# A change to a kernel

A Trainium2 kernel in Tile. Each change is traced through the code before it is run; then its result is given, and at the end why.

## The inputs

From the reference program:

~~~python
D_MODEL = 1024
BATCH = 1
SEQ = 512
DEPTH = 2
BLOCK = 128
EPS = 1e-6
ROPE_BASE = 10000.0
MLA_HEADS = 8
MLA_NOPE = 64
MLA_ROPE = 32
MLA_V = 64
MLA_Q_RANK = 384
MLA_KV_RANK = 256
SB_HEADS = 8
SB_DIM = 64
RET_HEADS = 8
RET_DK = 64
RET_DV = 64
BRANCH_WIDTH = 512
N_BRANCH = 3
D_FF = 4 * D_MODEL
IN_SIZES = (MLA_Q_RANK, MLA_KV_RANK, MLA_ROPE,
            SB_HEADS * SB_DIM, SB_HEADS * SB_DIM, SB_HEADS * SB_DIM,
            RET_HEADS * RET_DK, RET_HEADS * RET_DK, RET_HEADS * RET_DV, RET_HEADS * RET_DV,
            N_BRANCH * D_MODEL)
D_IN = sum(IN_SIZES)
kernel_name = "hybrid_mla_stickbreak_retention_gated"
_drawn_inputs = setup_inputs
def setup_inputs(seed: int = 0) -> dict:
    key = jax.random.key(seed)
    ks = jax.random.split(key, 16)
    f32 = jnp.float32
    def dense(k, shape, fan_in):
        return jax.random.normal(k, shape, f32) * fan_in ** -0.5
    def gain(k, shape):
        return 1.0 + 0.02 * jax.random.normal(k, shape, f32)
    x = jax.random.normal(ks[0], (BATCH, SEQ, D_MODEL), f32)
    offset = jax.random.randint(ks[1], (BATCH, 1), 0, 1024, dtype=jnp.int32)
    positions = offset + jnp.arange(SEQ, dtype=jnp.int32)[None, :]
    return {
        "x": x,
        "positions": positions,
        "norm_mix_g": gain(ks[2], (DEPTH, D_MODEL)),
        "w_in": dense(ks[3], (DEPTH, D_MODEL, D_IN), D_MODEL),
        "mla_q_norm_g": gain(ks[4], (DEPTH, MLA_Q_RANK)),
        "mla_w_uq": dense(ks[5], (DEPTH, MLA_Q_RANK, MLA_HEADS * (MLA_NOPE + MLA_ROPE)), MLA_Q_RANK),
        "mla_kv_norm_g": gain(ks[6], (DEPTH, MLA_KV_RANK)),
        "mla_w_ukv": dense(ks[7], (DEPTH, MLA_KV_RANK, MLA_HEADS * (MLA_NOPE + MLA_V)), MLA_KV_RANK),
        "ret_norm_g": gain(ks[8], (DEPTH, RET_HEADS * RET_DV)),
        "w_branch": dense(ks[9], (DEPTH, N_BRANCH, BRANCH_WIDTH, D_MODEL), BRANCH_WIDTH),
        "w_out": dense(ks[10], (DEPTH, D_MODEL, D_MODEL), D_MODEL),
        "norm_mlp_g": gain(ks[11], (DEPTH, D_MODEL)),
        "w_up": dense(ks[12], (DEPTH, D_MODEL, D_FF), D_MODEL),
        "w_down": dense(ks[13], (DEPTH, D_FF, D_MODEL), D_FF),
        "final_norm_g": gain(ks[14], (D_MODEL,)),
    }
def setup_inputs(seed=0):
    import zlib
    import numpy as np
    out = dict(_drawn_inputs(seed))
    spreads = {}
    factors = {'mla_q_norm_g': 8.0, 'mla_kv_norm_g': 8.0, 'ret_norm_g': 7.434, 'final_norm_g': 2.861}
    for name, (base, spread) in spreads.items():
        noise = np.random.default_rng([zlib.crc32(name.encode()), seed]).standard_normal(out[name].shape)
        drawn = base * np.exp(spread * noise) if base else spread * noise
        out[name] = __import__('jax').numpy.asarray(drawn.astype(out[name].dtype))
    for name, factor in factors.items():
        out[name] = (out[name] * factor).astype(out[name].dtype)
    return out
~~~

## The kernel

This version passes the check below. Parts that the changes do not touch are left out, as marked.

~~~python
from collections import deque
from contextlib import ExitStack
import numpy as np
import concourse.bass as bass
import concourse.tile as tile
from concourse import mybir
from concourse._compat import with_exitstack
F32 = mybir.dt.float32
R = mybir.dt.float32r
I32 = mybir.dt.int32
AF = mybir.ActivationFunctionType
ALU = mybir.AluOpType
AX = mybir.AxisListType
P = 128
D = 1024
S = 512
DEPTH = 2
EPS = 1e-6
NT = S // P
KD = D // P
DFF = 4096
HEADS = 8
PAIRS = HEADS // 2
# ... lines 24 to 31 left out
K_ZETA = K_XI + PAIRS * P
K_CD = K_ZETA + HEADS
K_FREQ = K_CD + PAIRS
K_END = K_FREQ + 32
G_MIX, G_MLP, G_CQ, G_CKV, G_RET, G_FIN, G_END = 0, 16, 32, 38, 42, 50, 58
# ... lines 37 to 81 stand in the diff
            hi = self.his[s][:, : nk * w].rearrange("p (k c) -> p k c", c=w)
            lo = self.los[s][:, : nk * w].rearrange("p (k c) -> p k c", c=w)
            self.last = (nc.scalar.copy(hi, src).ins, nc.vector.tensor_sub(lo, src, hi.bitcast(F32)).ins)
        elif form == "kv":
            hi = self.his[s][:, : nk * w].rearrange("p (k c) -> p k c", c=w)
            lo = self.los[s][:, : nk * w].rearrange("p (k c) -> p k c", c=w)
            for k in range(nk):
                a = src[:, k].rearrange("p (h s d) -> p h s d", s=2, d=64)
                b = hi[:, k].rearrange("p (s h d) -> p h s d", s=2, d=64)
                nc.scalar.copy(b, a)
                nc.vector.tensor_sub(lo[:, k].rearrange("p (s h d) -> p h s d", s=2, d=64), a, b.bitcast(F32))
        else:
            w = 128
            hi = self.his[s][:, : nk * w].rearrange("p (k c) -> p k c", c=w)
            lo = self.los[s][:, : nk * w].rearrange("p (k c) -> p k c", c=w)
            if form == 0:
                parts = [(0, 0, 96), (96, 80, 16), (112, 64, 16)]
            else:
                parts = [(64, 0, 64), (0, 64, 32), (32, 80, 16), (48, 64, 16)]
            for dst, at, n in parts:
                nc.scalar.copy(hi[:, :, dst : dst + n], src[:, :, at : at + n])
            for dst, at, n in parts:
# ... lines 104 to 114 stand in the diff
    def take(self, n=1):
        while self.n_split < self.n_take + n:
            self.split()
        got = list(range(self.n_take, self.n_take + n))
        self.n_take += n
        self.pump()
        return got, [self.views[u] for u in got]
    def done(self, got):
        for u in got:
            del self.views[u]
            self.free.append(self.slot.pop(u))
@with_exitstack
def trunk_kernel(
# ... lines 128 to 138 left out
    w_down: bass.AP,
    consts: bass.AP,
    out: bass.AP,
):
    nc = tc.nc
    sb = ctx.enter_context(tc.tile_pool(name="sb", bufs=1))
    psum = ctx.enter_context(tc.tile_pool(name="psum", bufs=1, space=bass.MemoryType.PSUM))
# ... lines 146 to 152 stand in the diff
        i = slots.popleft()
        t = sb.tile([P, 512], dtype, name=f"slot{i}", tag=f"slot{i}")
        owner[id(t)] = (i, t)
        return t
    def get2():
        return get(R), get(R)
    def put(*ts):
        for t in ts:
# ... lines 161 to 168 stand in the diff
    W = Weights(nc, raws, his, los, ahead=2)
    zt = deque(psum.tile([P, 2, 512], F32, name=f"z{i}", tag=f"z{i}") for i in range(2))
    tt = deque(psum.tile([P, 512], F32, name=f"t{i}", tag=f"t{i}") for i in range(2))
    dt = deque(psum.tile([P, 512], F32, name=f"d{i}", tag=f"d{i}")[:, :] for i in range(2))
    spare = [z[:, e] for z in zt for e in range(2)]
    def rot(q):
        t = q.popleft()
        q.append(t)
        return t
    phase = {"set": None, "first": None, "all": []}
    order = mybir.DependencyInfo(mybir.DependencyClass.NoSync, mybir.DependencyReason.DATA)
    def use_set(name):
# ... lines 181 to 183 left out
        for i in phase["all"]:
            tc.add_manual_dep(pre, i.name, order, reason="table set")
        phase.update(set=name, first=pre, all=[])
    def table(out, in_, func, **kw):
        i = nc.scalar.activation(out, in_, func, **kw).ins
        tc.add_manual_dep(i, phase["first"].name, order, reason="table set")
# ... lines 190 to 196 stand in the diff
        later.append((clock["t"] + delay, fn))
    def run_later():
        while later and later[0][0] <= clock["t"]:
            later.popleft()[1]()
    def flush():
# ... lines 202 to 224 stand in the diff
            a = live[0]
            if a[3] is not None:
                if isinstance(a[3], str):
                    if a[3] not in ready:
                        return
# ... lines 230 to 233 left out
            except StopIteration:
                live.popleft()
                if live:
                    live[0][1] = max(live[0][1], clock["t"])
    def finish():
        flush()
        while live:
# ... lines 241 to 244 left out
    def drive(dense):
        for y in dense:
# ... lines 247 to 254 left out
            W.pump()
            advance()
    def planes(ap, k):
        return ap.rearrange("(k p) c -> p k c", p=P)
    def plan_T(ap, width=256):
        v = planes(ap, 0)
        nk, cols = v.shape[1], v.shape[2]
        for c in range(0, cols, width):
            w = min(width, cols - c)
            step = 1024 // nk
            W.chunk([(v[:, :, c : c + w], 0)], nk, w, [(0, nk, a, a + min(step, w - a), None) for a in range(0, w, step)])
    def plan_N(ap, width=256):
        v = planes(ap, 0)
        nk, cols = v.shape[1], v.shape[2]
        for c in range(0, cols, width):
            W.chunk([(v[:, :, c : c + width], 0)], nk, width, [(0, nk // 2, 0, width, None), (nk // 2, nk, 0, width, None)])
    def plan_wide(ap):
# ... lines 272 to 277 stand in the diff
            plan_T(wi[:, C_SBQ : C_SBQ + 256], 128 if l == 0 else 256)
            plan_T(wi[:, C_SBK : C_SBK + 256])
            plan_N(wi[:, C_SBV : C_SBV + 256])
            v = planes(wi[:, C_SBV + 256 : C_SBV + 512], 0)
            kp = planes(wi[:, C_KPE : C_KPE + 32], 0)
            W.chunk([(v[:, 0:6], 0), (kp[:, 0:6], 256)], 6, 288, [(0, 3, 0, 288, None), (3, 6, 0, 288, None)])
            W.chunk([(v[:, 6:8], 0), (kp[:, 6:8], 256)], 2, 288, [(0, 2, 0, 288, None)])
# ... lines 285 to 289 left out
            uq = planes(mla_w_uq[l], 0)
            ukv = planes(mla_w_ukv[l], 0)
            def plan_uq(h0):
                W.chunk([(uq[:, :, h0 * 96 : h0 * 96 + 384], 0)], 3, 384, [(0, 3, 96 * e, 96 * e + 96, e % 2) for e in range(4)])
            def plan_ukv(i):
                W.chunk([(ukv[:, :, i * 512 : i * 512 + 512], 0)], 2, 512, [(0, 2, 0, 512, "kv")])
# ... lines 296 to 299 left out
            def plan_gates(n):
                for m in range(0, KD, GATE_RUN[n]):
                    w = GATE_RUN[n] * P
                    plan_T(wi[:, C_GATE + n * D + m * P : C_GATE + n * D + m * P + w])
                    plan_T(w_branch[l, n][:, m * P : m * P + w])
            plan_gates(1)
            plan_wide(wi[:, C_RQ : C_RQ + 512])
            plan_wide(wi[:, C_RK : C_RK + 512])
            plan_gates(0)
            plan_gates(2)
# ... lines 310 to 316 stand in the diff
    causal = buf("causal", [P, P])
    decay = buf("decay", [P, 2, PAIRS * P])
    xi = buf("xi", [P, PAIRS, P])
    zeta = buf("zeta", [P, HEADS])
    cdec = buf("cdec", [P, PAIRS])
    freq = buf("freq", [P, 32])
    gain = buf("gain", [P, G_END])
    rhalf = buf("rhalf", [P, DEPTH * 4])
    ones = buf("ones", [P, 1])
    mhalf = buf("mhalf", [P, HEADS])
    cos = buf("cos", [P, NT, 32])
    sin = buf("sin", [P, NT, 32])
    base = buf("base", [P, NT, 64])
    rcos = buf("rcos", [P, NT, 32])
    rsin = buf("rsin", [P, NT, 32])
    rstd_b = buf("rstd_b", [P, S])
    rkv_b = buf("rkv_b", [P, S])
    small = deque(buf(f"small{i}", [P, HEADS]) for i in range(10))
# ... lines 335 to 341 left out
    def to_rstd(ms, n, width, power=-0.5):
        a = tiny()
        nc.vector.tensor_scalar(a[:, :width], ms, 1.0 / n, EPS, op0=ALU.mult, op1=ALU.add)
        r = tiny()
        nc.gpsimd.tensor_tensor(r[:, :width], a[:, :width], mhalf[:, :width], op=ALU.pow)
        return r
    def token_sums(parts, n=NT):
        ps = rot(tt)
        for t in range(n):
            for i, a in enumerate(parts):
                nc.tensor.matmul(
                    ps[:, t : t + 1], a[:, t * P : (t + 1) * P], ones, start=(i == 0), stop=(i == len(parts) - 1)
                )
        return ps[:, :n]
    def row_sums(ps, sq):
        nc.tensor.matmul(ps, ones.to_broadcast([P, P]), sq, start=True, stop=True)
    def spread_to(ps, r, n=NT):
# ... lines 359 to 362 left out
    def spread(r, dst):
        ps = rot(tt)
        spread_to(ps, r)
        nc.vector.tensor_copy(dst, ps)
    def split_to(hi, lo, src, g=None):
        if g is None:
            nc.scalar.copy(hi, src)
            nc.vector.tensor_sub(lo, src, hi.bitcast(F32))
        else:
            nc.scalar.activation(hi, src, AF.Copy, scale=g)
            nc.vector.scalar_tensor_tensor(lo, in0=src, scalar=g, in1=hi.bitcast(F32), op0=ALU.mult, op1=ALU.subtract)
# ... lines 374 to 393 left out
    X = [(xh[k], xl[k]) for k in range(KD)]
    class Later:
        def __init__(self, parts, n, cols=slice(0, S)):
# ... lines 397 to 403 left out
    def tile_T(xs, evac):
        got, [(hi, lo)] = W.take()
        ps = dense_psum()
        nk = len(xs)
        yield from mm_T(ps, [hi[:, k] for k in range(nk)], [lo[:, k] for k in range(nk)], xs)
        W.done(got)
        evacuate(ps, lambda: evac(ps))
    def tiles_N(n_units, evac):
        got, vs = W.take(n_units)
# ... lines 413 to 420 left out
    def tiles_wide(evac):
        units = []
        for half in range(2):
            ps = [None, None]
            for u in range(4):
                if half == 0:
                    units.append(W.take())
                got, [(hi, lo)] = units[u]
                for i in range(2):
                    t = 2 * half + i
                    tok = slice(t * P, (t + 1) * P)
                    if u == 0:
                        ps[i] = dense_psum()
                    for kk in range(2):
                        k = 2 * u + kk
                        h, o = X[k][0][:, tok], X[k][1][:, tok]
                        nc.tensor.matmul(ps[i], h, hi[:, kk], start=(k == 0), stop=False)
                        nc.tensor.matmul(ps[i], h, lo[:, kk], start=False, stop=False)
                        nc.tensor.matmul(ps[i], o, hi[:, kk], start=False, stop=(k == KD - 1))
                        yield 681
                    if u == 3:
# ... lines 442 to 460 stand in the diff
    def mask(z, i, m):
        d = z[:, :, i * P : (i + 1) * P]
        nc.vector.tensor_add(d, d, m.unsqueeze(1).to_broadcast([P, 2, P]))
    def transposed_A(i, a):
        for e in range(2):
            ps = rot(tt)
            for m in range(i + 1):
                j = m if e == 0 else i - m
                nc.tensor.transpose(ps[:, m * P : (m + 1) * P], a[:, e, j * P : (j + 1) * P], ident)
            put_A(i, e, ps)
    def weighted(p, v, put_y):
        ps = rot(tt)
        for j in range(NT):
            for e in range(2):
                h = 2 * p + e
                nc.tensor.matmul(
# ... lines 477 to 481 left out
                    skip_group_check=True,
                )
        put_y(ps)
    def pairs_pipeline(first, second, last, need):
        units = [(p, i) for p in range(PAIRS) for i in range(NT)]
        n = len(units) + 2
        held = {}
# ... lines 489 to 501 left out
    def stick_breaking(qT, kT, v, yb):
# ... lines 503 to 523 left out
        def last(p):
# ... lines 525 to 529 left out
        def need(p):
            return f"sb{p}"
        yield from pairs_pipeline(first, transposed_A, last, need)
    def latent(qT, kT, v, ya):
        def first(p, i):
# ... lines 535 to 542 left out
            nc.vector.tensor_reduce(m[:, 0:2], z[:, :, :N], axis=AX.X, op=ALU.max, negate=True)
# ... lines 544 to 547 left out
            nc.vector.reciprocal(r[:, 0:2], s[:, 0:2])
# ... lines 549 to 551 left out
        def last(p):
            for h in (2 * p, 2 * p + 1):
                put(qT.pop(h), kT.pop(h))
            ya[p] = get2()
            weighted(p, v, lambda ps: split_to(*ya[p], ps))
            if p == PAIRS - 1:
                put(*v)
        def need(p):
# ... lines 560 to 566 stand in the diff
        def tput(*ts):
            for t in ts:
                if id(t) in owner:
                    put(t)
                else:
                    temps.append(t)
        def transposes(t):
            c = st[t]
            c["q"], c["k"], c["x"] = tget(), tget(), tget()
            ps = rot(tt)
            for p in range(PAIRS):
                nc.tensor.transpose(ps[:, p * P : (p + 1) * P], rq[t][:, p * P : (p + 1) * P], ident)
            nc.scalar.copy(c["q"], ps)
            if t:
                nc.vector.tensor_mul(c["x"], ps, xi.rearrange("p a c -> p (a c)"))
            ps = rot(tt)
            for p in range(PAIRS):
                nc.tensor.transpose(ps[:, p * P : (p + 1) * P], rk[t][:, p * P : (p + 1) * P], ident)
# ... lines 585 to 605 left out
        def outputs(t):
# ... lines 607 to 620 left out
            if t < NT - 1:
# ... lines 622 to 632 left out
                for e in range(2):
# ... lines 634 to 637 left out
                    add = ps[r, :256].rearrange("p (a d) -> p a d", a=PAIRS)
# ... lines 639 to 683 left out
        for t in range(NT):
# ... lines 685 to 687 left out
            if t:
                steps.append((store, t - 1))
            steps.append((outputs, t))
            steps.append((norms, t))
        steps.append((store, NT - 1))
        states = [get(), get()]
# ... lines 694 to 696 left out
        for i, (step, t) in enumerate(steps):
            yield (i + 1) / len(steps)
            step(t)
        put(*states)
    def setup():
        plan()
        xs = [get() for _ in range(KD)]
        nc.scalar.dma_start(gain, gains)
        for k in range(KD):
# ... lines 706 to 712 stand in the diff
        nc.gpsimd.dma_start(freq, consts[:, K_FREQ : K_FREQ + 32])
        nc.gpsimd.dma_start(strict, consts[:, K_STRICT : K_STRICT + P])
        nc.gpsimd.dma_start(causal, consts[:, K_CAUSAL : K_CAUSAL + P])
        nc.gpsimd.dma_start(decay.rearrange("p e c -> p (e c)"), consts[:, K_DEC : K_DEC + 1024])
        nc.gpsimd.dma_start(xi.rearrange("p a c -> p (a c)"), consts[:, K_XI : K_XI + 512])
# ... lines 718 to 721 left out
        for k in range(KD):
            split_to(xh[k], xl[k], xs[k], gain[:, G_MIX + k : G_MIX + k + 1])
        nc.scalar.activation(rhalf, gain[:, G_RET : G_RET + 8], AF.Copy, scale=0.5)
        box = {}
        def stat_first():
            for k in range(KD):
                i = nc.scalar.activation(xs[k], xs[k], AF.Square).ins
                tc.add_manual_dep(i, W.last[0].name, order, reason="after the first products' operands")
# ... lines 730 to 733 left out
        def tables():
# ... lines 735 to 737 left out
            tc.add_manual_dep(i, W.last[1].name, order, reason="after the first products' operands")
# ... lines 739 to 748 left out
            parts = []
# ... lines 750 to 754 left out
            src = ang
            for c in parts:
                nc.vector.scalar_tensor_tensor(r, in0=n, scalar=-c, in1=src, op0=ALU.mult, op1=ALU.add)
                src = r
# ... lines 759 to 770 left out
    def layer(l, box):
        held = {}
        def token_scale():
            r = box.pop("next")
            keep = held["rstd"] = buf(f"rstd_{l}", [P, NT])
# ... lines 776 to 786 left out
        def put_q(p):
            def go(ps):
                f, a, b, la, lb = get(), get(R), get(R), get(R), get(R)
                nc.vector.scalar_tensor_tensor(f, in0=ps, scalar=0.125, in1=rstd_b, op0=ALU.mult, op1=ALU.mult)
                for t, lo, r, o in ((a, la, slice(0, 64), slice(64, 128)), (b, lb, slice(64, 128), slice(0, 64))):
                    nc.scalar.copy(t[r], f[r])
                    nc.vector.tensor_sub(lo[r], f[r], t[r].bitcast(F32))
                    nc.vector.tensor_sub(lo[o], f[r], t[r].bitcast(F32))
                    nc.scalar.copy(t[o], f[r])
                put(f)
                sq[p] = (a, b, la, lb)
            return go
        def put_k(p):
            def go(ps):
                f, a, b = get(), get(R), get(R)
                nc.vector.tensor_mul(f, ps, rstd_b)
                for t, r, o in ((a, slice(0, 64), slice(64, 128)), (b, slice(64, 128), slice(0, 64))):
                    nc.scalar.copy(t[r], f[r])
                    nc.vector.tensor_sub(t[o], f[r], t[r].bitcast(F32))
                put(f)
                sk[p] = (a, b)
                ready.add(f"sb{p}")
            return go
# ... lines 810 to 815 stand in the diff
            yield from tile_T(X, put_k(p))
        yield from tiles_N(2, lambda ps, t: scaled_copy(sv[t][:, 0:256], ps[:, 0:256], t))
        def put_v2(ps, t):
            scaled_copy(sv[t][:, 256:512], ps[:, 0:256], t)
            scaled_copy(kpe[:, t], ps[:, 256:288], t)
        yield from tiles_N(3, put_v2)
        krot = get()
        def rotate_kpe():
            x1, x2 = kpe[:, :, 0:16], kpe[:, :, 16:32]
            c, s = cos[:, :, ::2], sin[:, :, ::2]
            tmp = get()
# ... lines 827 to 842 left out
            def go():
                ps = rot(tt)
                for t in range(NT):
                    nc.tensor.transpose(ps[:, t * P : (t + 1) * P], tmp[:, t * P : (t + 1) * P], ident)
                nc.scalar.copy(krot, ps)
                put(tmp)
# ... lines 849 to 858 left out
        def put_c(i):
            q = i < 3
            def go(ps):
                raw = get()
                hi, lo = get2()
                g = G_CQ + l * 3 + i if q else G_CKV + l * 2 + i - 3
                split_to(hi, lo, ps, gain[:, g : g + 1])
                nc.scalar.activation(raw, ps, AF.Square)
                cs[i] = (hi, lo)
                key = "q" if q else "kv"
                if key not in ssum:
                    ssum[key] = raw
                else:
                    nc.vector.tensor_add(ssum[key], ssum[key], raw)
                    put(raw)
                if i in (2, 4):
                    defer(lambda: stat_c(key, 384 if q else 256), 1500)
            return go
        tabs = {}
        def stat_c(key, n):
# ... lines 879 to 888 left out
            keep = held["r" + key] = buf(f"r{key}_{l}", [P, NT])
# ... lines 890 to 909 left out
        for dst in (rv, rg):
# ... lines 911 to 914 left out
        def put_mq(h):
            def go(ps):
                mq[h] = get()
                nc.vector.tensor_mul(mq[h], ps, tabs[h % 2])
                if h % 2:
                    ready.add(f"mla{h // 2}")
            return go
        def ukv(i):
            got, [(hi, lo)] = W.take()
            def put_mk(p):
                def go(ps):
                    for h, r in ((2 * p, slice(0, 64)), (2 * p + 1, slice(64, 128))):
                        o = slice(64, 128) if h % 2 == 0 else slice(0, 64)
                        mk[h] = get()
                        nc.vector.tensor_mul(mk[h][r], ps[r], rkv_b[r])
                        nc.scalar.copy(mk[h][o], krot[o])
# ... lines 931 to 970 left out
        def gates(n, ys, first, last):
            zs = []
            for m in range(0, KD, GATE_RUN[n]):
# ... lines 974 to 978 left out
                def put_branch(mm):
                    def go(ps):
                        z = zs.pop(0)
                        nc.vector.scalar_tensor_tensor(z, in0=z, scalar=1.0, in1=ps, op0=ALU.add, op1=ALU.mult)
                        if first:
                            merged[mm] = z
                        else:
                            nc.vector.tensor_add(merged[mm], merged[mm], z)
                            put(z)
                        if last:
                            hi, lo = get2()
                            nc.scalar.activation(hi, merged[mm], AF.Copy, scale=0.5)
                            nc.vector.scalar_tensor_tensor(
                                lo, in0=merged[mm], scalar=0.5, in1=hi.bitcast(F32), op0=ALU.mult, op1=ALU.subtract
                            )
                            put(merged[mm])
                            merged[mm] = (hi, lo)
# ... lines 996 to 1020 left out
        def put_rot(dst):
            def go(ps, t):
                A, B = get(), get()
                v = "p (h s f) -> p h s f"
                src, o, Av, Bv = (a.rearrange(v, h=HEADS, s=2) for a in (ps, dst[t], A, B))
                cv = rcos[:, t].unsqueeze(1).unsqueeze(1).to_broadcast([P, HEADS, 2, 32])
                sn = rsin[:, t].unsqueeze(1).unsqueeze(1).to_broadcast([P, HEADS, 2, 32])
                nc.vector.tensor_mul(Av, src, cv)
                nc.vector.tensor_mul(Bv, src, sn)
                nc.vector.tensor_sub(o[:, :, 0], Av[:, :, 0], Bv[:, :, 1])
                nc.vector.tensor_add(o[:, :, 1], Av[:, :, 1], Bv[:, :, 0])
                put(A, B)
            return go
        for dst in (rq, rk):
            yield from tiles_wide(put_rot(dst))
        defer(lambda: ready.add("ret"))
        yield ("finish",)
        yc = {p: get2() for p in range(PAIRS)}
        yield ("start", retention(l, rq, rk, rv, rg, yc), 44000)
        yield from gates(0, ya, False, False)
        yield ("finish",)
        ready.discard("ret")
        for p in range(PAIRS):
            ready.discard(f"sb{p}")
# ... lines 1045 to 1050 stand in the diff
                nc.gpsimd.dma_start(xm[k], x_dram[l][k])
        yield from gates(2, yc, False, True)
        defer(lambda: free_y(yc))
        defer(reload)
        stats = {}
        def new_x(m, g):
            q = get()
            nc.scalar.activation(q, xm[m], AF.Square)
            split_to(xh[m], xl[m], xm[m], gain[:, g + m : g + m + 1])
            if "s" not in stats:
                stats["s"] = q
            else:
                nc.vector.tensor_add(stats["s"], stats["s"], q)
                put(q)
        def put_out(m):
            def go(ps):
                nc.vector.tensor_add(xm[m], xm[m], ps)
                new_x(m, G_MLP + l * KD)
            return go
        M = Later(merged, KD)
        for m in range(KD):
            yield from tile_T(M, put_out(m))
        def free_M():
            for hi, lo in merged.values():
# ... lines 1075 to 1086 stand in the diff
            def go(ps):
                hi, lo = get2()
                h = get()
                nc.scalar.activation(h, ps, AF.Relu)
                nc.vector.tensor_mul(h, h, h)
                split_to(hi, lo, h)
                put(h)
                hid[m] = (hi, lo)
            return go
        def put_down(m, final):
            def go(ps):
                t = get()
                nc.vector.tensor_mul(t, ps, rstd2_b)
                nc.vector.tensor_add(xm[m], xm[m], t)
                put(t)
                if final:
                    new_x(m, G_MIX + (l + 1) * KD)
                    nc.gpsimd.dma_start(x_dram[l + 1][m], xm[m])
                    put(xm.pop(m))
            return go
        def put_last(m, c):
            def go(ps):
                q = get()
                v = xm[m][:, c]
                nc.vector.tensor_mul(q[:, :256], ps[:, :256], rstd2_b[:, c])
                nc.vector.tensor_add(v, v, q[:, :256])
                nc.scalar.activation(q[:, :256], v, AF.Square)
                nc.scalar.activation(v, v, AF.Copy, scale=gain[:, G_FIN + m : G_FIN + m + 1])
                if m == KD - 1:
                    stats["t"] = q
                elif "s" not in stats:
                    stats["s"] = q
                else:
                    nc.vector.tensor_add(stats["s"][:, :256], stats["s"][:, :256], q[:, :256])
                    put(q)
            return go
        def output(c):
            s, t = stats.pop("s"), stats.pop("t")
            r = to_rstd(token_sums([s, t], 2), D, 2)
            ps = rot(tt)
            spread_to(ps, r, 2)
            for m in range(KD):
# ... lines 1129 to 1135 stand in the diff
                for hf in range(2):
                    c = slice(hf * 256, hf * 256 + 256)
                    for m in range(KD):
                        yield from tile_T(Later(hid, KD, c), put_last(m, c))
                    defer(lambda c=c: output(c))
                return
            for m in range(KD):
                yield from tile_T(Later(hid, KD), put_down(m, g == 3))
            def free_h(hs):
                for hi, lo in hs:
                    put(hi, lo)
            hs = [hid.pop(k) for k in range(KD)]
            defer(lambda hs=hs: free_h(hs))
        def stat_next():
            box["next"] = to_rstd(token_sums([stats["s"]]), D, NT)
            put(stats.pop("s"))
        defer(stat_next, 3500)
# ... lines 1153 to 1182 left out
_OUTS = [((1024, 512), "float32")]
# ... lines 1184 to 1191 left out
def kernel(**inputs):
# ... lines 1193 to 1199 left out
    for name, a in _layout({n: inputs[n] for n in _INS}).items():
        arrays[f"in_{name}_dram"] = a
        args.append(nc.dram_tensor(f"in_{name}_dram", a.shape, _mybir.dt.from_np(a.dtype), kind="ExternalInput").ap())
    for i, (shape, dtype) in enumerate(_OUTS):
        dt = _mybir.dt.from_np(_np.dtype(dtype))
        args.append(nc.dram_tensor(f"out_{i}_dram", shape, dt, kind="ExternalOutput").ap())
# ... lines 1206 to 1208 left out
    got = tuple(r.results[0][f"out_{i}_dram"] for i in range(len(_OUTS)))
    return _np.ascontiguousarray(got[0].T)[None]
~~~

## The check

Each version is built for the chip and then run in the instruction-level simulator with its race detector on. The run must end, and the outputs must be finite and agree with the reference within bounds. A version can fail by a data race, a semaphore race, a deadlock, NaN or inf, wrong values, a read of memory that it has not written, or a refusal by the build. The simulator fills memory that was never written with NaN and refuses most reads of bytes that still belong to an earlier tile. Tile gives a tile its slot at its first write; tiles of one tag take their slots in the order in which the code first writes them, while other ready work may be reordered; a deadlock over slots is found when the kernel is built.

## Change 1, to the kernel above

~~~diff
--- before.py
+++ after.py
@@ -37,45 +37,99 @@
 class Weights:
     def __init__(self, nc, raws, his, los, ahead):
         self.nc = nc
-        self.raws = raws
         self.his = his
         self.los = los
         self.ahead = ahead
         self.chunks = []
         self.units = []
-        self.n_dma = 0
+        self.queues = {"c": deque(), "p": deque()}
+        self.pools = {"c": deque(raws), "p": deque()}
+        self.retired = []
+        self.bufs = {}
         self.n_split = 0
         self.n_take = 0
         self.free = deque(range(len(his)))
         self.slot = {}
         self.left = []
+        self.views = {}
     def chunk(self, srcs, k, cols, units):
         c = len(self.chunks)
         self.chunks.append((srcs, k, cols))
         self.left.append(len(units))
+        self.queues["c"].append(c)
         for u in units:
             self.units.append((c, u))
+    def block(self, kind, srcs):
+        c = len(self.chunks)
+        self.chunks.append((srcs, 4, 512))
+        self.left.append(None)
+        self.queues[kind].append(c)
+        return c
+    def product(self, fn, last):
+        self.units.append((None, (fn, last)))
     def raw(self, c):
         _, k, cols = self.chunks[c]
-        return self.raws[c % len(self.raws)][:, : k * cols].rearrange("p (k c) -> p k c", c=cols)
+        return self.bufs[c][1][:, : k * cols].rearrange("p (k c) -> p k c", c=cols)
+    def part(self, c, u):
+        b = self.bufs[c][1]
+        return b[u] if isinstance(b, tuple) else b[:, u * 1024 : (u + 1) * 1024]
+    def load(self, kind):
+        c = self.queues[kind].popleft()
+        self.bufs[c] = (kind, self.pools[kind].popleft())
+        if self.left[c] is not None:
+            view = self.raw(c)
+            for src, col in self.chunks[c][0]:
+                self.nc.sync.dma_start(view[:, :, col : col + src.shape[2]], src)
+            return
+        srcs = self.chunks[c][0]
+        if len(srcs) == 1:
+            b = self.bufs[c][1]
+            if isinstance(b, tuple):
+                for u in range(2):
+                    self.nc.sync.dma_start(self.wide(b[u]), srcs[0][:, 2 * u : 2 * u + 2])
+            else:
+                self.nc.sync.dma_start(b[:, :2048].rearrange("p (k c) -> p k c", c=512), srcs[0])
+            return
+        for n, src in enumerate(srcs):
+            for u in range(2):
+                self.nc.gpsimd.dma_start(
+                    self.wide(self.part(c, u)),
+                    src[:, 2 * u : 2 * u + 2],
+                    **({"accum_op": ALU.add} if n else {}),
+                )
+    @staticmethod
+    def wide(a):
+        return a.rearrange("p (k c) -> p k c", c=512)
     def dma(self):
-        c = self.n_dma
-        if c >= len(self.chunks):
+        self.load("c")
+    def feed(self):
+        for kind in ("c", "p"):
+            while self.queues[kind] and self.pools[kind]:
+                self.load(kind)
+    def release(self, c):
+        kind, b = self.bufs.pop(c)
+        if any(b is r for r in self.retired):
             return
-        self.n_dma += 1
-        view = self.raw(c)
-        for src, col in self.chunks[c][0]:
-            self.nc.sync.dma_start(view[:, :, col : col + src.shape[2]], src)
-    def start(self):
-        for _ in range(len(self.raws)):
-            self.dma()
+        self.pools[kind].append(b)
+        self.feed()
     def split(self):
         nc = self.nc
         u = self.n_split
-        c, (k0, k1, c0, c1, form) = self.units[u]
+        c, what = self.units[u]
         s = self.free.popleft()
         self.slot[u] = s
         self.n_split += 1
+        if c is None:
+            fn, last = what
+            src = fn()
+            hi, lo = self.his[s][:, :1024], self.los[s][:, :1024]
+            nc.scalar.copy(hi, src)
+            nc.vector.tensor_sub(lo, src, hi.bitcast(F32))
+            self.views[u] = (self.wide(hi), self.wide(lo))
+            if last is not None:
+                self.release(last)
+            return
+        k0, k1, c0, c1, form = what
         src = self.raw(c)[:, k0:k1, c0:c1]
         nk, w = k1 - k0, c1 - c0
         if form is None:
@@ -104,11 +158,10 @@
                 nc.vector.tensor_sub(
                     lo[:, :, dst : dst + n], src[:, :, at : at + n], hi[:, :, dst : dst + n].bitcast(F32)
                 )
-        self.views = getattr(self, "views", {})
         self.views[u] = (hi, lo)
         self.left[c] -= 1
         if self.left[c] == 0:
-            self.dma()
+            self.release(c)
     def pump(self):
         while self.free and self.n_split < min(len(self.units), self.n_take + self.ahead):
             self.split()
@@ -146,7 +199,7 @@
     dram = ctx.enter_context(tc.tile_pool(name="dram", bufs=1, space=bass.MemoryType.DRAM))
     def buf(name, shape, dt=F32):
         return sb.tile(shape, dt, name=name, tag=name)
-    N_SLOTS = 44
+    N_SLOTS = 42
     slots = deque(range(N_SLOTS))
     owner = {}
     def get(dtype=F32):
@@ -161,8 +214,21 @@
             slots.append(owner.pop(id(t))[0])
     xh = [buf(f"xh{k}", [P, S], R) for k in range(KD)]
     xl = [buf(f"xl{k}", [P, S], R) for k in range(KD)]
-    work = deque(buf(f"work{i}", [P, 2, 512]) for i in range(3))
-    aT = buf("aT", [P, 5, 512])
+    extra = buf("extra", [P, 1024])
+    work = deque()
+    hold = {}
+    def attention_buffers():
+        work.extend(buf(f"work{i}", [P, 2, 512]) for i in range(3))
+        hold["aT"] = buf("aT", [P, 5, 512])
+    def mlp_buffers():
+        work.clear()
+        a = hold["wide"] = buf("aT", [P, 2048])
+        w = [buf(f"work{i}", [P, 1024]) for i in range(3)] + [extra]
+        W.pools["c"].append(a)
+        pairs = [(w[0], w[1]), (w[2], w[3])]
+        hold["pairs"] = pairs
+        W.pools["p"].extend(pairs)
+        W.feed()
     raws = [buf(f"raw{i}", [P, 2048]) for i in range(2)]
     his = [buf(f"whi{i}", [P, 1024], R) for i in range(4)]
     los = [buf(f"wlo{i}", [P, 1024], R) for i in range(4)]
@@ -190,7 +256,7 @@
         phase["all"].append(i)
     clock = {"t": 0}
     later = deque()
-    waiting = {}
+    lent = []
     ready = set()
     live = deque()
     def defer(fn, delay=0):
@@ -202,23 +268,24 @@
         while later:
             later.popleft()[1]()
     def dense_psum():
-        t = rot(dt)
-        while waiting.get(id(t)):
+        while not dt:
             later.popleft()[1]()
-        waiting[id(t)] = True
-        return t
+        return dt.popleft()
     def lend():
-        dt.extend(spare)
+        if not lent:
+            lent.append(True)
+            dt.extend(spare)
     def reclaim():
-        while any(waiting.get(id(t)) for t in spare):
+        lent.clear()
+        while not all(any(t is q for q in dt) for t in spare):
             later.popleft()[1]()
-        for t in spare:
-            if t in dt:
-                dt.remove(t)
+        own = [t for t in dt if not any(t is q for q in spare)]
+        dt.clear()
+        dt.extend(own)
     def evacuate(ps, fn):
         def go():
             fn()
-            waiting[id(ps)] = False
+            dt.append(ps)
         defer(go)
     def advance():
         while live:
@@ -272,6 +339,30 @@
         v = planes(ap, 0)
         for k in range(0, KD, 4):
             W.chunk([(v[:, k : k + 4], 0)], 4, 512, [(0, 2, 0, 512, None), (2, 4, 0, 512, None)])
+    def plan_strassen(ap):
+        v = planes(ap, 0)
+        w11, w12, w21, w22 = (v[:, 4 * i : 4 * i + 4, 512 * j : 512 * j + 512] for i in range(2) for j in range(2))
+        b11 = W.block("c", [w11])
+        s3 = W.block("p", [w12, w22])
+        s1 = W.block("p", [w11, w12])
+        b22 = W.block("c", [w22])
+        b21 = W.block("c", [w21])
+        def add(dst, a, b, u):
+            d = W.part(dst, u)
+            nc.vector.tensor_add(d, W.part(a, u), W.part(b, u))
+            return d
+        def plain(c, last=True):
+            for u in range(2):
+                W.product(lambda u=u: W.part(c, u), c if u and last else None)
+        plain(b11)
+        plain(s3, False)
+        for u in range(2):
+            W.product(lambda u=u: add(s3, s1, b22, u), None)
+        for u in range(2):
+            W.product(lambda u=u: add(s3, s3, b21, u), s3 if u else None)
+        plain(s1)
+        plain(b21)
+        plain(b22)
     def plan():
         for l in range(DEPTH):
             wi = w_in[l]
@@ -310,7 +401,10 @@
             plan_T(w_out[l])
             for g in range(4):
                 plan_T(w_up[l][:, g * D : g * D + D])
-                for _ in range(2 if (l, g) == (DEPTH - 1, 3) else 1):
+                if g < 3:
+                    plan_strassen(w_down[l][g * D : g * D + D, :])
+                    continue
+                for _ in range(2 if l == DEPTH - 1 else 1):
                     plan_T(w_down[l][g * D : g * D + D, :])
     ident = buf("ident", [P, P])
     strict = buf("strict", [P, P])
@@ -442,19 +536,20 @@
                         evacuate(ps[i], lambda t=t, q=ps[i]: evac(q, t))
                 if half == 1:
                     W.done(got)
-    flatA = aT.rearrange("p r c -> p (r c)")
     def put_A(i, e, ps):
+        aT = hold["aT"]
         if e == 0:
             dst = aT[:, 0 : i + 1, i * P : (i + 1) * P]
         else:
             a = (3 - i) * 512
-            dst = flatA[:, a : a + (i + 1) * 640].rearrange("p (m x) -> p m x", x=640)[:, :, 512:640]
+            dst = aT.rearrange("p r c -> p (r c)")[:, a : a + (i + 1) * 640].rearrange("p (m x) -> p m x", x=640)[:, :, 512:640]
         src = ps[:, : (i + 1) * P].rearrange("p (m x) -> p m x", x=P)
         if e == 0:
             nc.scalar.copy(dst, src)
         else:
             nc.vector.tensor_copy(dst, src)
     def get_A(e, j):
+        aT = hold["aT"]
         if e == 0:
             return aT[:, j, j * P :]
         return aT[:, 4 - j, : 512 - j * P]
@@ -560,7 +655,7 @@
             return f"mla{p}"
         yield from pairs_pipeline(first, transposed_A, last, need)
     def retention(l, rq, rk, rv, rg, yc):
-        temps = deque(aT[:, r] for r in range(5))
+        temps = deque(hold["aT"][:, r] for r in range(5))
         st = [{} for _ in range(NT)]
         def tget():
             return temps.popleft() if temps else get()
@@ -706,7 +801,7 @@
             nc.sync.dma_start(xs[k], x_dram[0][k])
             if k == 0:
                 W.dma()
-        W.dma()
+        W.feed()
         posi = buf("posi", [P, NT], I32)
         nc.gpsimd.dma_start(posi, positions)
         nc.gpsimd.dma_start(ident, consts[:, K_ID : K_ID + P])
@@ -810,6 +905,7 @@
         def scaled_copy(dst, ps, t):
             nc.scalar.activation(dst, ps, AF.Copy, scale=held["rstd"][:, t : t + 1])
         lend()
+        attention_buffers()
         for p in (0, 1):
             yield from tile_T(X, put_q(p))
         for p in (0, 1):
@@ -1045,6 +1141,8 @@
             ready.discard(f"mla{p}")
         free_y(ya)
         xm = {}
+        lend()
+        mlp_buffers()
         def reload():
             for k in range(KD):
                 xm[k] = get()
@@ -1075,12 +1173,15 @@
                 put(hi, lo)
         defer(free_M)
         rstd2_b = rkv_b
+        scale = {}
         def stat_mlp():
-            ps = rot(tt)
-            row_sums(ps, stats["s"])
+            keep = scale["+"] = buf(f"rmlp_{l}", [P, NT])
+            nc.vector.tensor_scalar(keep, token_sums([stats["s"]]), 1.0 / D, EPS, op0=ALU.mult, op1=ALU.add)
             put(stats.pop("s"))
-            nc.vector.tensor_scalar(rstd2_b, ps, 1.0 / D, EPS, op0=ALU.mult, op1=ALU.add)
-            nc.vector.reciprocal(rstd2_b, rstd2_b)
+            nc.vector.reciprocal(keep, keep)
+            minus = scale["-"] = buf(f"nmlp_{l}", [P, NT])
+            nc.vector.tensor_scalar_mul(minus, keep, -1.0)
+            spread(keep, rstd2_b)
         defer(stat_mlp, 3500)
         hid = {}
         def put_up(m):
@@ -1129,7 +1230,149 @@
                 nc.vector.tensor_mul(xm[m][:, c], xm[m][:, c], ps[:, :256])
                 nc.sync.dma_start(out[m * P : (m + 1) * P, c], xm[m][:, c])
             put(s, t)
+        acc = {}
+        def strassen():
+            H, parts = {}, {}
+            def put_h(m):
+                i, q, b = m // 4, m % 4 // 2, m % 2
+                def go(ps):
+                    if b == 0:
+                        for t in range(2):
+                            H[t, i, q] = get()
+                    h = get()
+                    nc.scalar.activation(h, ps, AF.Relu)
+                    for t in range(2):
+                        c = slice(t * 256, t * 256 + 256)
+                        nc.scalar.activation(H[t, i, q][:, b * 256 : b * 256 + 256], h[:, c], AF.Square)
+                    put(h)
+                return go
+            def split_part(name, src, free=True):
+                got = parts[name] = []
+                for q in range(2):
+                    hi, lo = get2()
+                    split_to(hi, lo, src[q])
+                    got.append((hi, lo))
+                if free:
+                    put(*src)
+            def block(t, i):
+                return [H[t, i, q] for q in range(2)]
+            def ready_early():
+                split_part("P1", block(0, 0), False)
+                s = [get() for _ in range(2)]
+                for q in range(2):
+                    nc.vector.tensor_sub(s[q], H[0, 0, q], H[1, 0, q])
+                split_part("P7", s)
+            def ready_sums():
+                for q in range(2):
+                    nc.vector.tensor_sub(H[1, 0, q], H[1, 1, q], H[1, 0, q])
+                    nc.vector.scalar_tensor_tensor(
+                        H[0, 0, q], in0=H[1, 0, q], scalar=-1.0, in1=H[0, 0, q], op0=ALU.mult, op1=ALU.subtract
+                    )
+                split_part("P6", block(0, 0), False)
+            def ready_s4():
+                for q in range(2):
+                    nc.vector.scalar_tensor_tensor(
+                        H[0, 0, q], in0=H[0, 1, q], scalar=-1.0, in1=H[0, 0, q], op0=ALU.mult, op1=ALU.subtract
+                    )
+                put(*block(0, 1))
+                split_part("P3", block(0, 0))
+            banks = {}
+            def take_banks(name):
+                banks[name] = [dense_psum() for _ in range(2)]
+            def product(name, bank, begin, end):
+                if begin:
+                    take_banks(bank)
+                for u in range(2):
+                    got, [(hi, lo)] = W.take()
+                    for t in range(2):
+                        c = slice(t * P, (t + 1) * P)
+                        for kk in range(2):
+                            h, o = (a.rearrange("p (k c) -> p k c", c=256)[:, kk, c] for a in parts[name][u])
+                            ps = banks[bank][t]
+                            a = u == 0 and kk == 0
+                            z = u == 1 and kk == 1
+                            nc.tensor.matmul(ps, h, hi[:, kk], start=begin and a, stop=False, skip_group_check=True)
+                            nc.tensor.matmul(ps, h, lo[:, kk], start=False, stop=False, skip_group_check=True)
+                            nc.tensor.matmul(
+                                ps, o, hi[:, kk], start=False, stop=end and z, skip_group_check=True
+                            )
+                            yield 681
+                    W.done(got)
+                for hi, lo in parts.pop(name):
+                    put(hi, lo)
+            def add_to(bank, i, j, sign):
+                def go():
+                    for t in range(2):
+                        ps = banks[bank][t]
+                        r = scale[sign][:, 2 * i + t : 2 * i + t + 1]
+                        key = (2 * i + t, j)
+                        if key not in acc:
+                            acc[key] = get()
+                            nc.scalar.activation(acc[key], ps, AF.Copy, scale=r)
+                        else:
+                            nc.vector.scalar_tensor_tensor(
+                                acc[key], in0=ps, scalar=r, in1=acc[key], op0=ALU.mult, op1=ALU.add
+                            )
+                return go
+            def give(bank):
+                def go():
+                    dt.extend(banks.pop(bank))
+                return go
+            for m in range(KD):
+                yield from tile_T(X, put_h(m))
+                if m == 3:
+                    defer(ready_early)
+            defer(ready_sums)
+            need("P1", parts)
+            yield from product("P1", "B", True, False)
+            defer(add_to("B", 0, 0, "+"))
+            yield from product("P7", "D", True, False)
+            defer(add_to("D", 1, 1, "-"))
+            defer(lambda: split_part("P4", block(1, 1)))
+            need("P6", parts)
+            yield from product("P6", "B", False, False)
+            defer(add_to("B", 1, 0, "+"))
+            defer(lambda: split_part("P5", block(1, 0)))
+            need("P4", parts)
+            yield from product("P4", "D", False, True)
+            defer(add_to("D", 1, 0, "+"))
+            defer(give("D"))
+            defer(lambda: split_part("P2", block(0, 1), False))
+            need("P5", parts)
+            yield from product("P5", "B", False, False)
+            defer(add_to("B", 1, 1, "-"))
+            defer(ready_s4)
+            need("P2", parts)
+            yield from product("P2", "A", True, True)
+            defer(add_to("A", 0, 0, "+"))
+            defer(give("A"))
+            need("P3", parts)
+            yield from product("P3", "B", False, True)
+            defer(add_to("B", 0, 1, "-"))
+            defer(give("B"))
+        def need(name, parts):
+            while name not in parts:
+                later.popleft()[1]()
+        def fold(m):
+            def go():
+                ps = rot(tt)
+                for t in range(NT):
+                    a = acc[t, m // 4][:, m % 4 * P : (m % 4 + 1) * P]
+                    nc.tensor.transpose(ps[:, t * P : (t + 1) * P], a, ident)
+                nc.vector.tensor_add(xm[m], xm[m], ps)
+                if m % 4 == 3:
+                    put(*(acc.pop((t, m // 4)) for t in range(NT)))
+            return go
         for g in range(4):
+            if g < 3:
+                if g == 2 and l < DEPTH - 1:
+                    W.retired.extend(hold["pairs"])
+                yield from strassen()
+                continue
+            for m in range(KD):
+                defer(fold(m), 3000 + 4000 * m)
+            if l < DEPTH - 1:
+                W.retired.append(hold["wide"])
             for m in range(KD):
                 yield from tile_T(X, put_up(m))
             if (l, g) == (DEPTH - 1, 3):
~~~

### Trace

1. Hunks in order.
 - `Weights`: two queues ("c", "p"), buffer pools, `block`/`product` units, accumulating gpsimd DMAs, `release`/`retired`.
 - `N_SLOTS` 44 to 42; new `extra` [P,1024]; tags `work0..2` and `aT` reallocated per phase.
 - PSUM: `dt` becomes a free list; `lend`/`reclaim`/`evacuate` rewritten.
 - `plan_strassen`: five blocks and 14 units for each `w_down` group g<3.
 - `put_A`, `get_A`, `retention` read `hold["aT"]`.
 - `W.feed()` in setup; `attention_buffers()`, `lend()`, `mlp_buffers()` in the layer.
 - `stat_mlp` builds per-token `rmlp_l`, `nmlp_l` and spreads.
 - `strassen`, `need`, `fold`, and the g loop.

2. Algebra. Write a for the hidden blocks H[t,i] and w for the weight blocks. Weight operands in unit order are w11, w12+w22, w11+w12+w22, that plus w21, w11+w12, w21, w22. The products are taken as P1, P7, P6, P4, P5, P2, P3, the same order.
 - Left operands: P1 a11; P7 a11-a21; `ready_sums` makes H[1,0]=a22-a21 and H[0,0]=-(a22-a21)-a11, used by P6; P4 a22; P5 a22-a21; P2 a12; `ready_s4` makes -a12-H[0,0] for P3.
 - This is Winograd's form with columns negated: c11=P1+P2; c21=P1+P6+P7+P4; c22=-(P1+P6+P7+P5); c12=-(P1+P6+P5+P3).
 - `add_to`: B→(0,0)+ is P1; D→(1,1)- is -P7; B→(1,0)+ is P1+P6; D→(1,0)+ is P7+P4; B→(1,1)- is P1+P6+P5; A→(0,0)+ is P2; B→(0,1)- is P1+P6+P5+P3. All four sums match.

3. Indices. `put_h(5)`: i=1, q=0, b=1; H[t,1,0][:, 256:512] holds plane 5, tokens 256t..256t+255. In `product`, unit u and kk select `parts[name][u]` plane kk, and `hi[:, kk]` is weight plane 2u+kk of the block. The planes agree. Output is [128,512] fp32, one 2 KiB bank. The scale column `2*i+t` is the token tile. The hidden layer lacks rstd, and relu squared carries rstd², which `keep` is (reciprocal without a root).

4. Can a bank be read too late? `add_to("B",0,0)` is deferred after P1 and must be traced before P6 adds. `need("P6")` may already be satisfied by `ready_sums`, so it does not force it. P7 lies between, with eight yields of 681. The queue head then has no future time: `stat_mlp`'s 3500 lies before all eight up tiles, and the folds are queued only after g=2. The exact clock lines of `drive` are left out, but `run_later` tests `later[0][0] <= clock["t"]` and a zero delay meets it. Before P4, `need("P4")` pops the split queued behind `add_to("D",1,1)`. P5 is forced behind `add_to("B",1,0)`, and P3 behind `add_to("B",1,1)`.

5. Written bits. Bank B: P1's first matmul has start, and P7 uses other banks. P6, P5 and P3 add with `start=False`. The PSUM page of the Trainium skill says such a matmul adds where the bit is set and that a synchronised read in the middle of a group is allowed; Vector and Scalar reads do not change bits. Every P1 matmul covers all 512 columns, 128 partitions. A bank holds only one group, so no foreign start clears it.

6. Bank supply. `dt` has 2 own and 4 spare banks. B and D use four; D is given back before A is needed, leaving two or more, and `dense_psum` forces deferred work otherwise. `give` returns the same objects, so `t is q` in `reclaim` holds. Could `reclaim` run twice without a `lend` and empty `later`? Its call site is left out; the printed `lend()` calls sit in the layer body and are guarded by `lent`, which suits one reclaim per layer. No printed line shows a second call.

7. Weight buffers. During the MLP, pool c has raw0, raw1 and wide. When w11's second unit is split, w22 and w21 are the next two c chunks, already or then loaded, so `self.bufs[c]` exists for P6 and P4. Both stay held until P2 and P3 while one buffer serves the next w_up chunk. Pool p has two pairs: s3 and s1 load at `mlp_buffers`, before their units are reached, as `ahead` is 2. s3 is overwritten by `add` only after its plain units were split, and is released after the second w21 add; s1 after P5.

8. Retirement. Before g=2 in layer 0, both pairs hold g=2's blocks; their releases drop them. Layer 1's blocks wait for the new pairs. `wide` is retired at g=3, where it holds one of the next chunks, and is dropped after it, well before layer 1 rewrites tag `aT`. `retired` keeps the old objects alive, so identity cannot be confused. `extra` is never reallocated.

9. Does the accumulating DMA race? `load` issues a copy, then `accum_op` into the same `part(c, u)`. The DMA page of the Trainium skill says accumulation needs gpsimd and that only the earlier DMA's semaphore orders the two. The destination is the same tile range, a write after a write that Tile orders with a wait. Both sides are [128,2,512]; a cast is not indicated.

10. Reused tags. `mlp_buffers` runs after `yield ("finish",)`, so retention's `aT` reads and the pipelines' `work` reads are traced before the new tiles' first DMA. Layer 1's `attention_buffers` follows the last reads of the old pairs and wide. Setup's left-out lines cannot be checked for `work`/`aT`.

11. Slots. Worst for g=1: xm 8, acc 8, H 8, P1+P7+P6 parts 12: 36 of 42. In g=3, counted as if all were held together: xm 8, acc 8, hid 16, h 1: at most 33. H is empty after P3 is split. `split_part` frees sources after both splits, `product` frees parts after its matmuls, and `fold` frees acc at m=3 and 7 after their transposes. The attention peak under 42 is in lines left out. Space: minus two 2 KiB slots, plus 4 KiB `extra`, plus four tiny tiles, so it barely moves.

12. `fold` runs before `put_down`/`put_last` because the deferred list is first in, first out. Its long delays hold back later evacuations, but six banks and forced pops in `dense_psum` keep tracing alive. acc [tokens, features] transposes into `ps[:, t*P...]` with `ident`, fp32 to fp32; `tensor_add` has one PSUM input.

13. Precision: operands are sums of a few blocks, each split into hi and lo with three products. Growth over the direct form is a small factor on an already small error.

14. Weighing: no printed fault. The riskiest new access is the read of bank B between P1 and P6, closed by P7's yields and the zero-delay `defer`. Residual doubt lies in unseen slot peaks and the `reclaim` call site. A pass is expected.

Verdict before the run: it passes the check (chance of passing: 77 in 100).

### Result

The version passed the check. It also gave the right result on a Trainium2 chip.

## Why change 1 passed

A near version deadlocked:

~~~text
DeadlockException: Deadlock detected!
Tile work0_6333 (needed by I-6753, InstActivation from kernel.py::253) is waiting for a slot of tag 'work0' (without tag= or offset=, a tile's tag is its name) of pool 'sb' (bufs=1); all of that tag's slots are held by work0_3417.
Tile work1_6334 (needed by I-6793, InstActivation from kernel.py::253) is waiting for a slot of tag 'work1' (without tag= or offset=, a tile's tag is its name) of pool 'sb' (bufs=1); all of that tag's slots are held by work1_3418.
[cut]
~~~

From that version to this one:

~~~diff
--- before.py
+++ after.py
@@ -227,4 +227,5 @@
         W.pools["c"].append(a)
         pairs = [(w[0], w[1]), (w[2], w[3])]
+        hold["pairs"] = pairs
         W.pools["p"].extend(pairs)
         W.feed()
@@ -1175,8 +1176,8 @@
         scale = {}
         def stat_mlp():
-            r = to_rstd(token_sums([stats["s"]]), D, NT)
+            keep = scale["+"] = buf(f"rmlp_{l}", [P, NT])
+            nc.vector.tensor_scalar(keep, token_sums([stats["s"]]), 1.0 / D, EPS, op0=ALU.mult, op1=ALU.add)
             put(stats.pop("s"))
-            keep = scale["+"] = buf(f"rmlp_{l}", [P, NT])
-            nc.vector.tensor_copy(keep, r[:, :NT])
+            nc.vector.reciprocal(keep, keep)
             minus = scale["-"] = buf(f"nmlp_{l}", [P, NT])
             nc.vector.tensor_scalar_mul(minus, keep, -1.0)
@@ -1365,4 +1366,6 @@
         for g in range(4):
             if g < 3:
+                if g == 2 and l < DEPTH - 1:
+                    W.retired.extend(hold["pairs"])
                 yield from strassen()
                 continue
~~~

The easiest place to break is a weight buffer that outlives its phase. `plan()` queues every layer's blocks at the start, so queue "p" holds 12 blocks: two layers, three groups, two each. `release` appends the buffer to its pool and calls `feed`, which loads whatever block comes next, whichever layer needs it.

In layer 0 the last two releases come in g=2. Without retirement, each would put a block of layer 1 into a layer 0 pair built from tags `work0` to `work2` and `extra`. Those bytes are read only in layer 1's MLP. Yet `attention_buffers()` of layer 1 first needs fresh tiles of `work0` to `work2`, with `bufs=1`. New tile waits for old tile's last reader; that reader comes after the attention that writes the new tile.

The near version's message fits: `work0_6333`, needed by an `InstActivation`, waits while `work0_3417` holds the slot, and `work1` likewise. The message names no layer, but the waiting tiles are first written by an activation, while the pair tiles of `mlp_buffers` are first written by DMA. So in the printed code the waiters are layer 1's attention tiles, and the holders, the tiles of those tags before them, are layer 0's pair tiles.

`hold["pairs"] = pairs` and `W.retired.extend(hold["pairs"])` close it: `any(b is r for r in self.retired)` matches the same tuples and drops them. The hunk in `stat_mlp` touches no tile of these tags; it changes the scale from rstd to its square. One slot per tag at `bufs=1` comes from the message; the cycle from the code. The near program was never built, so it was not run.

The trace in hindsight. The deciding step is 8: "both pairs hold g=2's blocks; their releases drop them". The recount agrees: g=1's s3 and s1 are both released before g=2 begins, and identity is kept because pool and `retired` share the tuples. Step 10 adds that layer 1's `attention_buffers` follows the old tiles' last reads. Recounted: eight yields per product, six free banks, 36 and at most 33 slots of 42, and all four Winograd sums. Step 14 named bank B as riskiest, while the near failure was in retirement. Steps 4, 6, 10 and 11 leaned partly on left-out lines (`drive`, the `reclaim` call site, setup, the attention peak). The passing build settles the doubts over slots and over `reclaim` emptying `later`.

To carry over. When prefetch buffers share single-slot tags with another phase's tiles, and the load queue spans layers, check that the last releases of a phase do not refill the old tile with a later layer's data.
